# Two stacks of multi-branch attention, convolution and delta-rule layers

A Trainium2 kernel in Tile, and a series of changes to it. Each change is traced through the code, then its result is given.

The kernel keeps 256 tokens of width 1024 in `x_t` and runs `first_layer` and `second_layer` blocks, each of which adds its branches back through `residual`. `load_unit` supplies weights as a high and a low part, and `gemm_a` sums three products of such parts in `pg` banks; smaller products go through `pm` banks. `PLACE` maps each tile made by `slot` to an SBUF tag with one buffer, in most cases shared by several tiles, and Tile gives a tile that buffer at its first write and orders all engines by its own semaphores. In `second_layer`, `inverse` builds the inverse of I − N by doubling block sizes from 1 to 64, and `delta` applies it to the values. `put_y` gathers four 512-column outputs in `yh` and `yl`, which the last `gemm_a` calls read.

## The inputs

The reference program's inputs, by name, type and shape:

~~~text
x: float32 [1, 256, 1024]
positions: int32 [1, 256]
g_mix: float32 [2, 1024]
w_in: float32 [2, 1024, 10052]
b_gate: float32 [2, 4096]
g_qa: float32 [2, 128]
g_ka: float32 [2, 128]
g_kidx: float32 [2, 64]
w_oa: float32 [2, 512, 1024]
cb_conv_w: float32 [2, 31, 512]
cb_conv_b: float32 [2, 512]
cb_ln_g: float32 [2, 512]
cb_ln_b: float32 [2, 512]
w_ob: float32 [2, 512, 1024]
cc_conv_w: float32 [2, 3, 512]
w_oc: float32 [2, 512, 1024]
w_od: float32 [2, 512, 1024]
w_merge: float32 [2, 1024, 1024]
g_ffn: float32 [2, 1024]
w_ffn_gate: float32 [2, 1024, 2816]
w_ffn_up: float32 [2, 1024, 2816]
ffn_conv_w: float32 [2, 3, 2816]
w_ffn_down: float32 [2, 2816, 1024]
norm_w_2: float32 [2, 1024]
w_in_2: float32 [2, 1024, 3752]
mla_q_norm_2: float32 [2, 256]
mla_w_uq_2: float32 [2, 256, 384]
mla_kv_norm_2: float32 [2, 128]
mla_w_ukv_2: float32 [2, 128, 512]
gdn_conv_w_2: float32 [2, 4, 1536]
gdn_A_log_2: float32 [2, 4]
gdn_dt_bias_2: float32 [2, 4]
gdn_norm_w_2: float32 [2, 128]
w_out_2: float32 [2, 1024, 1024]
t5_table_2: float32 [32, 4]
final_norm_w_2: float32 [1024]
~~~

## The kernel

This version passes the check below. Parts that the changes do not touch are left out, as marked.

~~~python
import math
from contextlib import ExitStack
import numpy as np
import concourse.bass as bass
import concourse.tile as tile
from concourse import mybir
from concourse._compat import with_exitstack
F32 = mybir.dt.float32
F32R = mybir.dt.float32r
BF16 = mybir.dt.bfloat16
I32 = mybir.dt.int32
U8 = mybir.dt.uint8
AF = mybir.ActivationFunctionType
ALU = mybir.AluOpType
AX = mybir.AxisListType
P = 128
S = 256
NT = S // P
D = 1024
KD = D // P
L = 2
H = 4
DFF = 2816
NF = DFF // P
TAPS = 31
EPS = 1e-6
NEG = -1.0e30
UNIT = 2048
def _plan_first():
    u = []
    def a_type(key, arr, kt, ranges):
        k = 0
        while k < kt:
            kc = min(4, kt - k)
            u.append((key, arr, k, kc, ranges))
            k += kc
# ... lines 37 to 66 left out
    def one(key, arr, kt, kc, ranges):
        for k in range(0, kt, kc):
            u.append((key, arr, k, kc, ranges))
# ... lines 70 to 85 left out
def _index(plan):
    d = {}
    for i, (key, arr, k0, kc, ranges) in enumerate(plan):
        mult = len(arr) if isinstance(arr, tuple) else 1
        n = mult * sum(b - a for a, b in ranges)
        d.setdefault(key, []).append((i, kc, n))
    return d
# ... lines 93 to 95 left out
    def __init__(self, *items):
        self.at, self.n = {}, 0
        for name, n in items:
            self.at[name] = (self.n, self.n + n)
            self.n += n
    def __call__(self, name):
        return self.at[name]
# ... lines 103 to 109 left out
CST = _Cols(
# ... lines 111 to 114 left out
LEVELS = (1, 2, 4, 8, 16, 32, 64)
def _constants():
    f = np.float32
    c = np.zeros((P, CST.n), f)
    def put(name, v):
        a, b = CST(name)
        c[: v.shape[0], a:b] = v
# ... lines 122 to 134 left out
    put("m_sjt", np.concatenate([sjt, z], 1))
    inv = np.float32(500000.0) ** (-(np.arange(16, dtype=f) * f(2.0)) / f(32))
    put("inv_freq", np.broadcast_to(inv.astype(f), (P, 16)))
    inv2 = f(1.0) / (f(10000.0) ** (np.arange(0, 32, 2, dtype=f) / f(32)))
    ang = (np.arange(S, dtype=f)[:, None] * inv2[None, :]).astype(f)
    for nm, fn in (("cos2", np.cos), ("sin2", np.sin)):
        t = fn(ang.astype(np.float64)).astype(f).reshape(NT, P, 1, 16).transpose(1, 0, 2, 3)
        put(nm, np.broadcast_to(t, (P, NT, H, 16)).reshape(P, -1))
    dist = np.maximum(255 - np.arange(384), 0)
    nf = np.maximum(dist, 1).astype(f)
# ... lines 145 to 147 left out
    oh[bucket, np.arange(384)] = 1.0
    put("onehot", oh)
    lv = np.zeros((P, len(LEVELS), P), np.float32)
    for n, s in enumerate(LEVELS):
        same = (i[:, None] // (2 * s)) == (i[None, :] // (2 * s))
        low = ((i[:, None] // s) % 2 == 1) & ((i[None, :] // s) % 2 == 0) & same
        lv[:, n] = low if n else low.T
    return c, lv.reshape(P, -1)
def lay_out(inp):
    inp = {k: np.asarray(v) for k, v in inp.items()}
    out = {}
    def pack(plan):
        w = np.zeros((L, len(plan), P, UNIT), np.float32)
        for l in range(L):
            for i, (key, arr, k0, kc, ranges) in enumerate(plan):
                srcs = arr if isinstance(arr, tuple) else (arr,)
                o = 0
                n = len(srcs) * sum(b - a for a, b in ranges)
                dst = w[l, i, :, : kc * n].reshape(P, kc, n)
                for s in srcs:
                    for a, b in ranges:
                        blk = inp[s][l, k0 * P:(k0 + kc) * P, a:b]
                        dst[:, :, o:o + b - a] = blk.reshape(kc, P, b - a).transpose(1, 0, 2)
                        o += b - a
        return w
# ... lines 173 to 176 left out
    def feat(v):
        return v.reshape(-1, P).T
# ... lines 179 to 181 left out
    for l in range(L):
        def put(dst, cols, name, v):
            a, b = cols(name)
            dst[l, :, a:b] = v
        def taps(name):
            w = inp[name][l]
            return w.reshape(w.shape[0], -1, P).transpose(2, 1, 0).reshape(P, -1)
# ... lines 189 to 202 left out
        put(p2, PAR2, "kvn", feat(inp["mla_kv_norm_2"][l]))
        put(p2, PAR2, "conv", taps("gdn_conv_w_2"))
        put(p2, PAR2, "gnw", feat(inp["gdn_norm_w_2"][l]))
        put(p2, PAR2, "alog", inp["gdn_A_log_2"][l][None])
# ... lines 207 to 213 left out
    out["fnorm"] = np.ascontiguousarray(inp["final_norm_w_2"].reshape(1, D))
    out["cst"], out["lvl"] = _constants()
    return out
@with_exitstack
def kernel_body(ctx: ExitStack, tc: tile.TileContext, ins, out, n1=L, n2=L, final=True):
    nc = tc.nc
    PS = bass.MemoryType.PSUM
    cp = ctx.enter_context(tc.tile_pool(name="cp", bufs=1))
    wp = ctx.enter_context(tc.tile_pool(name="wp", bufs=1))
    ap_ = ctx.enter_context(tc.tile_pool(name="acts", bufs=1))
    sp = ctx.enter_context(tc.tile_pool(name="slots", bufs=1))
    tp = ctx.enter_context(tc.tile_pool(name="small", bufs=4))
    psg = ctx.enter_context(tc.tile_pool(name="psg", bufs=4, space=PS))
    psm = ctx.enter_context(tc.tile_pool(name="psm", bufs=4, space=PS))
    dp = ctx.enter_context(tc.tile_pool(name="dram", bufs=1, space=bass.MemoryType.DRAM))
    vec, act, pe, pool = nc.vector, nc.scalar, nc.tensor, nc.gpsimd
    uid = [0]
    def nm(base):
        uid[0] += 1
        return f"{base}_{uid[0]}"
    def slot(base, dtype=F32):
        where = PLACE[base]
        n = 512 if where.startswith("h") else 1024
        return sp.tile([P, n], dtype, tag=where, name=nm(base), bufs=1)
    def pm(base="pm"):
        return psm.tile([P, 512], F32, tag="pm", name=nm(base))
    def pg(base="pg"):
        return psg.tile([P, 512], F32, tag="pg", name=nm(base))
    def small(shape, base="sm", dtype=F32, bufs=None):
        tag = "x".join(map(str, shape[1:])) if bufs is None else base
        return tp.tile(shape, dtype, tag=tag, name=nm(base), bufs=bufs or 4)
    def v3(t, a):
        return t.rearrange("p (a b) -> p a b", a=a)
    def f32(t):
        return t.bitcast(F32)
    def ident_act(o, i, scale=1.0, bias=0.0):
        act.activation(o, i, AF.Identity, bias=bias, scale=scale)
    def copy_act(o, i, scale=1.0):
        act.activation(o, i, AF.Copy, scale=scale)
    def tt(o, a, b, op):
        vec.tensor_tensor(o, a, b, op)
    def stt(o, a, s, b, op0, op1):
        vec.scalar_tensor_tensor(o, a, s, b, op0, op1)
    def ts(o, a, s1, op0, s2=None, op1=None):
        if op1 is None:
            vec.tensor_scalar(o, a, s1, None, op0)
        else:
            vec.tensor_scalar(o, a, s1, s2, op0, op1)
    def mm(o, lhsT, rhs, start=True, stop=True):
        pe.matmul(o, lhsT, rhs, start=start, stop=stop)
    x_t = ap_.tile([P, NT, D], F32, name="x_t")
    cst = cp.tile([P, CST.n], F32, name="cst")
    lvl = cp.tile([P, len(LEVELS), P], U8, name="lvl")
    par1 = [cp.tile([P, PAR1.n], F32, name=f"par1_{l}") for l in range(L)]
    par2 = [cp.tile([P, PAR2.n], F32, name=f"par2_{l}") for l in range(L)]
    pos_i = cp.tile([P, NT], I32, name="pos_i")
# ... lines 270 to 274 left out
    def C(name, parts=P):
        a, b = CST(name)
        return cst[:parts, a:b]
# ... lines 278 to 287 left out
    def urgent():
        return tc.high_priority(offset=WPRI)
    def Q(par, cols, name):
        a, b = cols(name)
        return par[:, a:b]
    def rsqrt(v, n):
        y = small([P, n], "rs_y")
        h = small([P, n], "rs_h")
        ts(y.bitcast(I32), v.bitcast(I32), 1, ALU.logical_shift_right)
        ts(y.bitcast(I32), y.bitcast(I32), -1.0, ALU.mult, float(0x5F3759DF), ALU.add)
        for _ in range(3):
            tt(h, y, y, ALU.mult)
            stt(h, h, -0.5, v, ALU.mult, ALU.mult)
            stt(y, h, 1.5, y, ALU.add, ALU.mult)
        return y
    def rms_r(ss, n, dim, eps=EPS, mul=None):
        v = small([P, n], "rs_v")
        ts(v, ss, 1.0 / dim, ALU.mult, eps, ALU.add)
        y = rsqrt(v, n)
        if mul is not None:
            ts(y, y, float(mul), ALU.mult)
        return y
    def load_unit(arr, l, i, kc, n):
        with urgent():
            st = wp.tile([P, UNIT], F32, tag="st", name=nm("st"), bufs=3)
            hi = wp.tile([P, UNIT], F32R, tag="hi", name=nm("hi"), bufs=2)
            lo = wp.tile([P, UNIT], F32R, tag="lo", name=nm("lo"), bufs=2)
# ... lines 315 to 320 left out
    def gemm_a(arr, l, key, xh, xl, ps=None, part=None):
        ps = ps or [pg(), pg()]
        k0 = 0
        plan = (INDEX1 if arr == "w1" else INDEX2)[key]
        kt = sum(kc for _, kc, _ in plan)
        for i, (at, kc, n) in enumerate(plan):
            if part in (None, i):
                wh, wl = load_unit(arr, l, at, kc, n)
                for tb in range(NT):
                    o = ps[tb][:, :n]
                    t0 = slice(tb * P, tb * P + P)
                    for k in range(kc):
                        a, b = xh(k0 + k)[:, t0], xl(k0 + k)[:, t0]
                        mm(o, a, wh[:, k, :], start=(k0 + k == 0), stop=False)
                        mm(o, a, wl[:, k, :], start=False, stop=False)
                        mm(o, b, wh[:, k, :], start=False, stop=(k0 + k == kt - 1))
            k0 += kc
        return ps
    def gemm_b(arr, l, key, xh, xl):
# ... lines 340 to 352 left out
        return res
    def split(src, base):
        hi, lo = slot(base + "h", F32R), slot(base + "l", F32R)
        copy_act(hi, src)
        tt(lo, src, f32(hi), ALU.subtract)
        return hi, lo
    def feat_k(t):
        return lambda k: t[:, k * S:(k + 1) * S]
    def quad_k(ts_):
        return lambda k: ts_[k // 4][:, (k % 4) * S:(k % 4 + 1) * S]
# ... lines 363 to 365 left out
    phase = {"n": 0}
    def split_T(src, g, ks, oh, ol):
        for k0 in range(ks[0], ks[0] + len(ks), 2):
            ps = pm()
# ... lines 370 to 395 left out
    def begin():
        g = gains[phase["n"]]
        phase["n"] += 1
        ss = phase["ss"]
        uh, ul = phase["u"]
        with urgent():
            st_ = small([P, NT], "ssum")
            tt(st_, ss[:, 0:NT], ss[:, NT:2 * NT], ALU.add)
            r = small([P, NT], "rx", bufs=2)
            vec.tensor_copy(r, rms_r(st_, NT, D))
            if g is None:
                return r, None, None
            xn = [slot(f"xn{tb}") for tb in range(NT)]
            for tb in range(NT):
                ts(xn[tb], x_t[:, tb, :], r[:, tb:tb + 1], ALU.mult)
            hh = ap_.tile([P, KD * S], F32R, tag="hh", name=nm("hh"))
            hl = ap_.tile([P, KD * S], F32R, tag="hl", name=nm("hl"))
            split_T(lambda tb: xn[tb], g, range(KD), feat_k(hh), feat_k(hl))
        return r, (quad_k(uh), quad_k(ul)), (feat_k(hh), feat_k(hl))
    def bcast_tok(col):
        p_ = pm()
        for tb in range(NT):
            mm(p_[:, tb * P:(tb + 1) * P], col[:, tb:tb + 1].to_broadcast([P, P]), ident)
        return p_[:, :S]
    def residual(ps, i):
        with urgent():
            for tb in range(NT):
                xs = x_t[:, tb, i * 512:(i + 1) * 512]
                tt(xs, xs, ps[tb], ALU.add)
        prep_half(i)
    def softmax_T(logits, addend, scale, pre=""):
        pT0, pT1 = slot(pre + "pT0"), slot(pre + "pT1")
        pT0v = v3(pT0, H)
        pT1v = v3(pT1[:, :H * P], H)
        lvs = []
        for tb in range(NT):
            W = P * (tb + 1)
            lv_ = slot(f"{pre}lt{tb}")[:, :H * W].rearrange("p (h w) -> p h w", h=H)
            lvs.append(lv_)
            for hs in (slice(0, H, 2), slice(1, H, 2)):
                ps = pm()
                pv = ps[:, :2 * W].rearrange("p (h w) -> p h w", h=2)
                for j in range(2):
                    logits(pv[:, j, :], hs.start + 2 * j, tb, W)
                tt(lv_[:, hs, :], pv, addend(tb, hs, W), ALU.add)
        for tb, lv_ in enumerate(lvs):
            mx = small([P, H], "mx")
            vec.tensor_reduce(mx, lv_, AX.X, ALU.max)
            nb = small([P, H], "nb")
            ts(nb, mx, -scale, ALU.mult)
            sm = small([P, H], "sum")
            for h in range(H):
                act.activation(lv_[:, h, :], lv_[:, h, :], AF.Exp, bias=nb[:, h:h + 1],
                               scale=scale, accum_out=sm[:, h:h + 1])
            rc = small([P, H], "rc")
            vec.reciprocal(rc, sm)
            for h in range(H):
                ts(lv_[:, h, :], lv_[:, h, :], rc[:, h:h + 1], ALU.mult)
        for tb, lv_ in enumerate(lvs):
            for sb in range(tb + 1):
                ps = pm()
                for h in range(H):
                    pe.transpose(ps[:, h * P:(h + 1) * P], lv_[:, h, sb * P:(sb + 1) * P], ident)
                dst = pT0v[:, :, tb * P:(tb + 1) * P] if sb == 0 else pT1v
                copy_act(dst, v3(ps, H))
        return pT0v, pT1v
    def pv_T(o, h, p0, p1, v):
        mm(o[:, 0:P], v(0), p0[:, h, 0:P])
        mm(o[:, P:S], v(0), p0[:, h, P:S], start=True, stop=False)
        mm(o[:, P:S], v(1), p1[:, h, :], start=False, stop=True)
    def rope(t1, t2, c, s, sh):
        n = sh[1] * sh[2] * sh[3]
        def tmp():
            return small([P, n], "rp", bufs=4).rearrange(
                "p (a b c) -> p a b c", a=sh[1], b=sh[2])
        a, b, e, f = tmp(), tmp(), tmp(), tmp()
        tt(a, t1, c, ALU.mult)
        tt(b, t2, s, ALU.mult)
        tt(e, t2, c, ALU.mult)
        tt(f, t1, s, ALU.mult)
        tt(t1, a, b, ALU.subtract)
        tt(t2, e, f, ALU.add)
    cosR = cp.tile([P, NT, H, 16], F32, name="cosR")
    sinR = cp.tile([P, NT, H, 16], F32, name="sinR")
# ... lines 480 to 513 left out
    def first_layer(l):
        par = par1[l]
        def W(name):
            return Q(par, PAR1, name)
# ... lines 518 to 527 left out
        QI = slot("QI")[:, :NT * 6 * 64].rearrange("p (t h d) -> p t h d", t=NT, h=6)
# ... lines 529 to 588 left out
        def glu_unit(i):
            p_ = gemm_b("w1", l, f"glu{i}", xh, xl)[0]
            with urgent():
                th = small([P, S], "row", bufs=4)
                act.activation(th, p_[:, S:2 * S], AF.Tanh, scale=0.5)
                stt(gluv[:, i, :], th, 1.0, p_[:, 0:S], ALU.add, ALU.mult)
        def conv_b(i, k0, k1):
            for k in range(k0, k1):
                sh = k
                w = cbw[:, i, TAPS - 1 - k:TAPS - k]
                if k == 0:
                    ts(cv[:, i, :], gluv[:, i, :], w, ALU.mult)
                else:
                    stt(cv[:, i, sh:], gluv[:, i, :S - sh], w, cv[:, i, sh:], ALU.mult, ALU.add)
        def qk_raw(key, xh, xl, scale):
            ps = gemm_a("w1", l, key, xh, xl)
            raw = slot("raw" + key)
            with urgent():
                for tb in range(NT):
                    ident_act(raw[:, tb * 512:(tb + 1) * 512], ps[tb], scale=scale(tb))
            return raw
        def qk_part(raw, key, gname):
# ... lines 611 to 621 left out
            T = slot(key + "T")
# ... lines 623 to 645 left out
        def gb_unit(i):
            p_ = gemm_b("w1", l, f"gb{i}", xh, xl)[0]
            with urgent():
                tt(cc[:, i * 512:(i + 1) * 512], cc[:, i * 512:(i + 1) * 512], p_, ALU.mult)
        def feat_major(key, sc_):
            t = slot(key + "T")
            for i in range(2):
                p_ = gemm_b("w1", l, f"{key}{i}", xh, xl)[0]
                with urgent():
                    copy_act(t[:, i * 512:(i + 1) * 512], p_, scale=sc_)
            return v3(t, H)
        def token_major(key):
            ps = gemm_a("w1", l, key, xh, xl)
            t = slot(key)
            with urgent():
                for tb in range(NT):
                    copy_act(t[:, tb * 512:(tb + 1) * 512], ps[tb])
            return v3(t, NT)
        def conv_out():
            for i in range(4):
                ident_act(cv[:, i, :], cv[:, i, :], scale=0.5, bias=W("cb_b")[:, i:i + 1])
            def mean(src):
                p_ = pm()
                for tb in range(NT):
                    for i in range(4):
                        mm(p_[:, tb:tb + 1], src[:, i, tb * P:(tb + 1) * P], ones[:, 0:1],
                           start=(i == 0), stop=(i == 3))
                return p_
# ... lines 674 to 689 left out
        def stick():
# ... lines 691 to 730 left out
            return heads_out(z0v, z1v, m["sv"], "yd")
        def heads_out(p0, p1, v, base):
            hi, lo = slot(base + "h", F32R), slot(base + "l", F32R)
            for h2 in range(2):
# ... lines 735 to 743 left out
        def dsa():
            def lg(o, h, tb, Wd):
                mm(o, m["qT"][:, h, tb * P:(tb + 1) * P], m["kT"][:, h, 0:Wd])
            p0, p1 = softmax_T(
                lg, lambda tb, hs, Wd: sel[tb].unsqueeze(1).to_broadcast([P, 2, Wd]),
                128 ** -0.5)
            return heads_out(p0, p1, m["av"], "ya")
        merged = [slot(f"mg{i}") for i in range(2)]
        nth = [0]
        def branch(b, key, yh, yl, first, last):
            th = [slot(f"gth{(2 * nth[0] + i) % 4}") for i in range(2)]
            nth[0] += 1
            for i in range(4):
                p_ = gemm_b("w1", l, f"gate{4 * b + i}", xh, xl)[0]
                for j in range(2):
                    c = 8 * b + 2 * i + j
                    o = ((i % 2) * 2 + j) * S
                    with urgent():
                        act.activation(th[i // 2][:, o:o + S], p_[:, j * S:(j + 1) * S], AF.Tanh,
                                       scale=0.5, bias=hbg[:, c:c + 1])
            y = yh() if yl is None else (yh, yl)
            for i in range(2):
                res = gemm_b("w1", l, f"{key}{i}", feat_k(y[0]), feat_k(y[1]))
                for j, p_ in enumerate(res):
                    t_ = th[i][:, j * 512:(j + 1) * 512]
                    m_ = merged[i][:, j * 512:(j + 1) * 512]
                    with urgent():
                        if first:
                            stt(m_, t_, 1.0, p_, ALU.add, ALU.mult)
                        else:
                            stt(t_, t_, 1.0, p_, ALU.add, ALU.mult)
                            tt(m_, m_, t_, ALU.add)
                        if last:
                            sl = slice((2 * i + j) * 512, (2 * i + j + 1) * 512)
                            copy_act(mh[:, sl], m_, scale=0.5)
                            stt(ml[:, sl], m_, 0.5, f32(mh[:, sl]), ALU.mult, ALU.subtract)
        def merged_parts():
            return (ap_.tile([P, KD * S], F32R, tag="hh", name=nm("mh")),
                    ap_.tile([P, KD * S], F32R, tag="hl", name=nm("ml")))
        m = {}
        steps = {
# ... lines 785 to 794 left out
            "glu": lambda: [glu_unit(i) for i in range(4)],
            "conv": lambda: [conv_b(i, 0, TAPS) for i in range(4)],
            "conv0": lambda: conv_b(0, 0, TAPS),
            "conv1": lambda: conv_b(1, 0, TAPS),
# ... lines 799 to 801 left out
            "yc": lambda: split(cc, "yc"),
            "yb": conv_out, "yd": stick, "ya": dsa,
        }
        branches = {"a": (0, "w_oa"), "b": (1, "w_ob"), "c": (2, "w_oc"), "d": (3, "w_od")}
        todo = ORDER1.split()
        outs = [t for t in todo if t.startswith("br_")]
        for t in todo:
            if t.startswith("br_"):
                if t == outs[-1]:
                    mh, ml = merged_parts()
                b, key = branches[t[3]]
                y = m["y" + t[3]]
                branch(b, key, y[0], y[1], t == outs[0], t == outs[-1])
            else:
                m[t] = steps[t]()
        for i in range(2):
            residual(gemm_a("w1", l, f"merge{i}", feat_k(mh), feat_k(ml)), i)
        r, (uh, ul), (xh, xl) = begin()
        rb = small([P, S], "row", bufs=4)
        with urgent():
            copy_act(rb, bcast_tok(r))
        n_early = 2
        fw = v3(W("ffn_w"), NF)
        ah = [slot(f"ah{i}", F32R) for i in range(6)]
        al = [slot(f"al{i}", F32R) for i in range(6)]
        for i in range(NF):
            if i < n_early:
                p0 = gemm_b("w1", l, f"ffn{i}", uh, ul)[0]
                p_ = small([P, 512], "th5", bufs=2)
                tt(v3(p_, 2), v3(p0, 2), rb.unsqueeze(1).to_broadcast([P, 2, S]), ALU.mult)
            else:
                p_ = gemm_b("w1", l, f"ffn{i}", xh, xl)[0]
            g_, u_ = p_[:, 0:S], p_[:, S:2 * S]
            a = small([P, S], "row", bufs=4)
            th = small([P, S], "row", bufs=4)
            ident_act(a, g_, scale=fw[:, i, 2:3])
            for k in (1, 2):
                stt(a[:, k:], g_[:, :S - k], fw[:, i, 2 - k:3 - k], a[:, k:], ALU.mult, ALU.add)
# ... lines 840 to 848 left out
    def t5_bias():
# ... lines 850 to 855 left out
        scr = dp.tile([H, 384], F32, name="t5_scr")
# ... lines 857 to 860 left out
        b1 = cp.tile([P, H, S], F32, name="bias_t1")
# ... lines 862 to 867 left out
    def second_layer(l):
        par = par2[l]
        def W(name):
            return Q(par, PAR2, name)
# ... lines 872 to 880 left out
        def scaled(key, o, n):
            ps = gemm_a("w2", l, key, uh, ul)
            for tb in range(NT):
                with urgent():
                    ident_act(o(tb), ps[tb][:, :n], scale=r[:, tb:tb + 1])
        def moba_v():
            m["cv"] = v3(slot("cvt")[:, :512], NT)
            scaled("cv", lambda tb: m["cv"][:, tb, :], S)
        def decay():
            ba = small([P, NT, 8], "ba", bufs=1)
            vec.tensor_copy(ba, mcv[:, :, 416:424])
# ... lines 892 to 915 left out
            for h in range(H):
                p_ = pm()
                ga, gb = (g_[:, tb, h:h + 1].to_broadcast([P, P]) for tb in range(NT))
                mm(p_[:, 0:P], ga, tri_le)
                mm(p_[:, P:S], ga, ones, start=True, stop=False)
# ... lines 921 to 923 left out
                stt(D1v[:, h, :], p_[:, P:S], gc[:, 1, h:h + 1], C("m_jt")[:, 0:P],
                    ALU.subtract, ALU.add)
            act.activation(D0, D0, AF.Exp)
            act.activation(D1[:, :512], D1[:, :512], AF.Exp)
            m.update(beta=beta, nbeta=nbeta, D0=D0v, D1=D1v)
        def mla_qkv():
            ssm = small([P, NT, 2], "ssm")
            jk = small([P, 512], "junk", BF16, bufs=1)
            for tb in range(NT):
                act.activation(jk[:, :256], mcv[:, tb, 0:256], AF.Square,
                               accum_out=ssm[:, tb, 0:1])
                act.activation(jk[:, :128], mcv[:, tb, 256:384], AF.Square,
                               accum_out=ssm[:, tb, 1:2])
            vv = small([P, NT, 2], "ssv")
            ts(vv[:, :, 0:1], ssm[:, :, 0:1], 1.0 / 256.0, ALU.mult, EPS, ALU.add)
            ts(vv[:, :, 1:2], ssm[:, :, 1:2], 1.0 / 128.0, ALU.mult, EPS, ALU.add)
            rm = rsqrt(vv.rearrange("p a b -> p (a b)"), 4)
            cT = slot("cT")
            pa, pb = pm(), pm()
            for tb in range(NT):
                for k in range(3):
                    o = (pa[:, k * S + tb * P:k * S + tb * P + P] if k < 2
                         else pb[:, tb * P:tb * P + P])
                    pe.transpose(o, mcv[:, tb, k * P:(k + 1) * P], ident)
            for k in range(2):
                ident_act(cT[:, k * S:(k + 1) * S], pa[:, k * S:(k + 1) * S],
                          scale=W("qn")[:, k:k + 1])
            ident_act(cT[:, 2 * S:3 * S], pb[:, :S], scale=W("kvn"))
            q96, k96, mv = slot("q96"), slot("k96"), slot("mv")
            q96v = q96[:, :NT * 384].rearrange("p (t h d) -> p t h d", t=NT, h=H)
            k96v = k96[:, :NT * 384].rearrange("p (t h d) -> p t h d", t=NT, h=H)
            mvv = mv[:, :512].rearrange("p (t h d) -> p t h d", t=NT, h=H)
            for tb in range(NT):
                p_ = pm()
                for k in range(2):
                    mm(p_[:, :384], cT[:, k * S + tb * P:k * S + tb * P + P],
                       wuq[:, k * 384:(k + 1) * 384], start=(k == 0), stop=(k == 1))
                rq, rk = rm[:, 2 * tb:2 * tb + 1], rm[:, 2 * tb + 1:2 * tb + 2]
                ident_act(q96[:, tb * 384:(tb + 1) * 384], p_[:, :384], scale=rq)
                p_ = pm()
                mm(p_, cT[:, 2 * S + tb * P:2 * S + tb * P + P], wukv[:, :512])
                pv_ = v3(p_, H)
                ident_act(k96v[:, tb, :, 0:64], pv_[:, :, 0:64], scale=rk)
                ident_act(mvv[:, tb, :, :], pv_[:, :, 64:128], scale=rk)
            c2 = C("cos2").rearrange("p (t h d) -> p t h d", t=NT, h=H)
            s2 = C("sin2").rearrange("p (t h d) -> p t h d", t=NT, h=H)
            rope(q96v[:, :, :, 64:80], q96v[:, :, :, 80:96], c2, s2, [P, NT, H, 16])
            kr = mcv[:, :, 384:416].unsqueeze(2)
            rope(kr[:, :, :, 0:16], kr[:, :, :, 16:32], c2[:, :, 0:1, :], s2[:, :, 0:1, :],
                 [P, NT, 1, 16])
            for h in range(H):
                vec.tensor_copy(k96v[:, :, h, 64:96], mcv[:, :, 384:416])
            qT6, kT6 = slot("qT6"), slot("kT6")
            for src, dst in ((q96v, qT6), (k96v, kT6)):
                dv = v3(dst, H)
                for tb in range(NT):
                    p_ = pm()
                    for h in range(H):
                        pe.transpose(p_[:96, h * P:(h + 1) * P], src[:, tb, h, :], ident)
                    copy_act(dv[:96, :, tb * P:(tb + 1) * P], v3(p_[:96, :], H))
            m.update(q6=v3(qT6, H), k6=v3(kT6, H), mv=mvv)
        def mla():
            def lg(o, h, tb, Wd):
                mm(o, m["q6"][:96, h, tb * P:(tb + 1) * P], m["k6"][:96, h, 0:Wd])
            def ad(tb, hs, Wd):
                t = C("m_tok_diag") if tb == 0 else C("m_tok")
                return t.unsqueeze(1).to_broadcast([P, 2, Wd])
            p0, p1 = softmax_T(lg, ad, 96 ** -0.5, "m")
            narrow_out(p0, p1, lambda sb, h: m["mv"][:, sb, h, :], gts[:, :512], 0)
        def narrow_out(p0, p1, v, g, c0):
            p_ = pm()
            for h in range(H):
                o = 64 * (h % 2)
                j = h // 2
                pv_T(p_[o:o + 64, j * S:(j + 1) * S], h, p0, p1, lambda sb, h=h: v(sb, h))
            y = small([P, 512], "th5", bufs=2)
            stt(y, p_, 0.5, g, ALU.mult, ALU.mult)
            put_y(y, c0, 512)
        def moba_qk():
            cqk = slot("cqk")
            m["cq"], m["ck"] = v3(cqk[:, :512], 2), v3(cqk[:, 512:], 2)
            for key, o, sc_ in (("cq", cqk[:, :512], 0.125), ("ck", cqk[:, 512:], 1.0)):
                p_ = gemm_b("w2", l, key, xh, xl)[0]
                with urgent():
                    copy_act(o, p_, scale=sc_)
        def moba():
            def lg(o, h, tb, Wd):
                r_ = slice(64 * (h % 2), 64 * (h % 2) + 64)
                mm(o, m["cq"][r_, h // 2, tb * P:(tb + 1) * P], m["ck"][r_, h // 2, 0:Wd])
            p0, p1 = softmax_T(lg, lambda tb, hs, Wd: bias2["b"][tb][:, hs, :], 1.0, "c")
            narrow_out(p0, p1, lambda sb, h: m["cv"][:, sb, h * 64:(h + 1) * 64],
                       gts[:, 512:], 512)
        cw = v3(W("conv"), 12)
        def conv4(key, f0):
            t = slot(key + "T")
            dst = v3(t, H)
            for i in range(2):
                p_ = gemm_b("w2", l, f"{key}{i}", xh, xl)[0]
                th = small([P, 512], "th5", bufs=2)
                for j in range(2):
                    w = cw[:, f0 + 2 * i + j, :]
                    o = dst[:, 2 * i + j, :]
                    pj = p_[:, j * S:(j + 1) * S]
                    with urgent():
                        ident_act(o, pj, scale=w[:, 3:4])
                        for k in (1, 2, 3):
                            stt(o[:, k:], pj[:, :S - k], w[:, 3 - k:4 - k], o[:, k:],
                                ALU.mult, ALU.add)
                dv = dst[:, 2 * i:2 * i + 2, :]
                act.activation(v3(th, 2), dv, AF.Tanh, scale=0.5)
                stt(dv, v3(th, 2), 1.0, dv, ALU.add, ALU.mult)
            return dst
        def squares(src, where):
            sq = slot(where)
            act.activation(v3(sq, H), src, AF.Square)
            p_ = pm()
            for tb in range(NT):
# ... lines 1041 to 1043 left out
            return p_[:, :NT * H]
        def heads_bcast(r_, h2):
            p_ = pm()
            for j in range(2):
                for tb in range(NT):
                    c = tb * H + 2 * h2 + j
                    mm(p_[:, j * S + tb * P:j * S + tb * P + P],
                       r_[:, c:c + 1].to_broadcast([P, P]), ident)
            return p_
# ... lines 1053 to 1076 left out
        def v_tok():
            vt = slot("vt")
            m["vt"] = v3(vt, NT)
            for tb in range(NT):
# ... lines 1081 to 1084 left out
                kl = m["klen"][:, tb * H:(tb + 1) * H].unsqueeze(2).to_broadcast([P, H, P])
                tt(v3(m["vt"][:, tb, :], H), v3(p_, H), kl, ALU.mult)
        def products():
            kT, qT, beta, nbeta = m["gk"], m["gq"], m["beta"], m["nbeta"]
            Nt, N01, A0, A1 = slot("Nt"), slot("N01"), slot("A0"), slot("A1")
            Nv = Nt.rearrange("p (b h t) -> p b h t", b=NT, h=H)
            N01v, A0v, A1v = v3(N01[:, :512], H), v3(A0, H), v3(A1[:, :512], H)
            for h in range(H):
                D0, D1 = m["D0"][:, h, :], m["D1"][:, h, :]
                p_ = pm()
                mm(p_[:, 0:S], kT[:, h, 0:P], kT[:, h, :])
                mm(p_[:, S:2 * S], kT[:, h, 0:P], qT[:, h, :])
                nb = nbeta[:, 0, h:h + 1]
                stt(Nv[:, 0, h, :], p_[:, 0:P], nb, D0[:, 0:P], ALU.mult, ALU.mult)
                stt(N01v[:, h, :], p_[:, P:S], nb, D0[:, P:S], ALU.mult, ALU.mult)
                stt(A0v[:, h, :], p_[:, S:2 * S], beta[:, 0, h:h + 1], D0, ALU.mult, ALU.mult)
                p_ = pm()
                mm(p_[:, 0:P], kT[:, h, P:S], kT[:, h, P:S])
                mm(p_[:, P:S], kT[:, h, P:S], qT[:, h, P:S])
                stt(Nv[:, 1, h, :], p_[:, 0:P], nbeta[:, 1, h:h + 1], D1, ALU.mult, ALU.mult)
                stt(A1v[:, h, :], p_[:, P:S], beta[:, 1, h:h + 1], D1, ALU.mult, ALU.mult)
            m.update(N=v3(Nt, NT * H), N01=N01v, A0=A0v, A1=A1v)
        def inverse():
            U = NT * H
            G = 2
            X, Y, T = v3(slot("X"), U), v3(slot("Y"), U), v3(slot("T2")[:, :U * 64], U)
            N = m["N"]
            def low(t, s):
                return t.rearrange("p u (b k s) -> p u b k s", k=2, s=s)[:, :, :, 0, :]
            def group(n, op, f, dst):
                for u0 in range(0, U, G):
                    p_ = pm()
                    for u in range(G):
                        op(p_[:, u * n:(u + 1) * n], u0 + u)
                    f(dst[:, u0:u0 + G], p_[:, :G * n].rearrange("p (u n) -> p u n", u=G))
            def flip(src, dst):
                group(P, lambda o, u: pe.transpose(o, src[:, u, :], ident), copy_act, dst)
            vec.tensor_copy(Y, ident.unsqueeze(1).to_broadcast([P, U, P]))
            vec.copy_predicated(Y, lvl[:, 0:1, :].to_broadcast([P, U, P]), N)
            flip(Y, X)
            for n in range(1, len(LEVELS) - 1):
                s = LEVELS[n]
                nb = P // (2 * s)
                xs = low(X, s)
                msk = low(lvl[:, n:n + 1, :], s)[:, 0].unsqueeze(1).to_broadcast([P, G, nb, s])
                def blocks(t):
                    return t.rearrange("p (b s) -> p b s", s=s)
                group(64, lambda o, u: mm(blocks(o), N[:, u, :], xs[:, u]), copy_act, T)
                group(64, lambda o, u: mm(o, Y[:, u, :], T[:, u, :]),
                      lambda o, i: vec.copy_predicated(
                          o, msk, i.rearrange("p u (b s) -> p u b s", s=s)), xs)
                flip(X, Y)
            lo_, hi_ = slice(0, 64), slice(64, P)
            for q in range(2):
                us = slice(4 * q, 4 * q + 4)
                p_ = pm()
                for u in range(4):
                    mm(p_[hi_, u * 64:u * 64 + 64], N[lo_, 4 * q + u, hi_], X[lo_, 4 * q + u, lo_])
                copy_act(T[hi_, us, :], v3(p_[hi_, :256], 4))
            for q in range(2):
                us = slice(4 * q, 4 * q + 4)
                p_ = pm()
                for u in range(4):
                    mm(p_[lo_, u * 64:u * 64 + 64], T[hi_, 4 * q + u, :], Y[hi_, 4 * q + u, hi_])
                copy_act(Y[lo_, us, hi_], v3(p_[lo_, :256], 4))
            m["Y"] = Y
        def delta():
            Y, vt = m["Y"], m["vt"]
            U0, U1 = slot("U0"), slot("U1")
            p_ = pm()
            for h in range(H):
                mm(p_[:, h * P:(h + 1) * P], Y[:, h, :], vt[:, 0, h * P:(h + 1) * P])
            copy_act(U0[:, :512], p_)
            p_ = pm()
            for h in range(H):
                mm(p_[:, h * P:(h + 1) * P], m["N01"][:, h, :], U0[:, h * P:(h + 1) * P])
            tt(U1[:, 512:], p_, vt[:, 1, :], ALU.add)
            p_ = pm()
            for h in range(H):
                mm(p_[:, h * P:(h + 1) * P], Y[:, 4 + h, :],
                   U1[:, 512 + h * P:512 + (h + 1) * P])
            copy_act(U1[:, :512], p_)
            og = slot("og")
            for h2 in range(2):
                p_ = pm()
                for j in range(2):
                    h = 2 * h2 + j
                    pv_T(p_[:, j * S:(j + 1) * S], h, m["A0"], m["A1"],
                         lambda sb, h=h: (U0, U1)[sb][:, h * P:(h + 1) * P])
                copy_act(og[:, h2 * 512:(h2 + 1) * 512], p_)
            vo = small([P, NT * H], "vo")
            ts(vo, squares(v3(og, H), "ogsq"), 1.0 / P, ALU.mult)
            tt(vo, vo, m["rq2"], ALU.mult)
            ts(vo, vo, EPS, ALU.add)
            tt(og, og, sz, ALU.mult)
            r_o = rsqrt(vo, NT * H)
            tt(r_o, r_o, m["rq"], ALU.mult)
            for h2 in range(2):
                p_ = heads_bcast(r_o, h2)
                sl = slice(h2 * 512, (h2 + 1) * 512)
                tt(og[:, sl], og[:, sl], p_, ALU.mult)
                put_y(og[:, sl], 1024 + h2 * 512, 512)
        gts, sz = slot("gts"), slot("sz")
        def silu2(key, dst):
            p_ = gemm_b("w2", l, key, xh, xl)[0]
            with urgent():
                act.activation(dst, p_, AF.Tanh, scale=0.5)
                stt(dst, dst, 1.0, p_, ALU.add, ALU.mult)
        def gz():
            for i in range(2):
                silu2(f"gz{i}", sz[:, i * 512:(i + 1) * 512])
            ts(sz, sz, W("gnw"), ALU.mult)
        yh, yl = {}, {}
        def put_y(t, c0, n):
            for c in range(c0, c0 + n, 512):
                i, sl = c // 1024, slice(c % 1024, c % 1024 + 512)
                if i not in yh:
                    yh[i], yl[i] = slot(f"yh{i}", F32R), slot(f"yl{i}", F32R)
                s_ = t[:, c - c0:c - c0 + 512]
                copy_act(yh[i][:, sl], s_)
                tt(yl[i][:, sl], s_, f32(yh[i][:, sl]), ALU.subtract)
        steps = {
            "mix": lambda: scaled("mix", lambda tb: mcv[:, tb, :], 424),
            "cv": moba_v, "decay": decay, "mlaqkv": mla_qkv, "mla": mla,
            "cqk": moba_qk, "moba": moba,
            "gk": lambda: m.update(gk=conv4("gk", 4)),
            "gq": lambda: m.update(gq=conv4("gq", 0)),
            "gv": lambda: m.update(gv=conv4("gv", 8)),
            "kn": k_lengths,
            "qn": q_lengths,
            "vt": v_tok, "prod": products, "inv": inverse, "delta": delta,
            "mgate": lambda: silu2("mgate", gts[:, :512]),
            "cgate": lambda: silu2("cgate", gts[:, 512:]),
            "gz": gz,
        }
        for t in ORDER2.split():
            steps[t]()
        ps = [[pg(), pg()] for _ in range(2)]
        for k in range(2):
            for i in range(2):
                gemm_a("w2", l, f"out{i}", quad_k(yh), quad_k(yl), ps[i], k)
                if k == 1:
                    residual(ps[i], i)
# ... lines 1228 to 1235 left out
    if final:
# ... lines 1237 to 1239 left out
        for tb in range(NT):
            o = slot(f"o{tb}")
            stt(o, x_t[:, tb, :], r[:, tb:tb + 1], fw, ALU.mult, ALU.mult)
            nc.sync.dma_start(out[tb * P:(tb + 1) * P, :], o)
    else:
        for tb in range(NT):
            nc.sync.dma_start(out[tb * P:(tb + 1) * P, :], x_t[:, tb, :])
WPRI = 3000
def _place():
    d = {}
    def put(text):
        for item in text.split():
            name, where = item.split(":")
            d[name] = where
    put("uh0:0 uh1:1 ul0:2 ul1:3 xn0:4 xn1:5 lvf:18 fnw:0 o0:1 o1:2")
    put("QI:6 rawaq:7 rawak:8 av:9 glu:10 sqT:11 skT:12 sv:13 cc:14 selm:15 lt0:16 lt1:17")
    put("yah:18 yal:19 cacc:0 aqT:1 akT:2 qkiT:3 rel:4 sc:5 sq:6 pT0:4 pT1:5")
    put("z0:16 a0:17 z1:h0 a1:h1 ydh:7 ydl:8 ych:4 ycl:5 ybh:18 ybl:19 mg0:15 mg1:6")
    put("gth0:1 gth1:2 gth2:9 gth3:3 lsq:11 lth:12")
    put("ah0:7 ah1:8 ah2:9 ah3:10 ah4:11 ah5:12 al0:13 al1:14 al2:16 al3:17 al4:18 al5:19")
    put("t5e:h2 hk:20 mc:6 cvt:h3 mv:h4 gkT:8 gqT:9 gvT:10 cqk:20 gts:12 sz:13")
    put("yh0:14 yh1:15 yl0:16 yl1:17 wuq:18 wukv:19 cT:7 q96:11 k96:0 qT6:1 kT6:2")
    put("D0:15 D1:h0 N01:h1 A0:0 A1:h2 gsq:17 ogsq:5 X:16 Y:4 T2:5 Nt:18 vt:19 U0:9 U1:10 og:8")
    put("mlt0:3 mlt1:6 mpT0:7 mpT1:11 clt0:3 clt1:6 cpT0:7 cpT1:11")
    return d
PLACE = _place()
ORDER2 = ("mix cv decay mlaqkv gk kn gq qn prod inv gv vt cqk mgate gz cgate mla moba delta")
ORDER1 = ("aq glu ak av sel0 qT sel1 kT ya sqT skT sv yd cc yc conv yb br_a br_d br_c br_b")
def kernel(**inputs):
    import concourse.bacc as _bacc
    from concourse.bass_utils import run_bass_kernel_spmd as _run
    nc = _bacc.Bacc("TRN2", target_bir_lowering=False, num_devices=1)
    arrays = {f"in_{k}_dram": v for k, v in lay_out(inputs).items()}
    ins = {}
    for name, a in arrays.items():
        ins[name[3:-5]] = nc.dram_tensor(
            name, a.shape, mybir.dt.from_np(a.dtype), kind="ExternalInput").ap()
    out = nc.dram_tensor("out_0_dram", (S, D), F32, kind="ExternalOutput").ap()
    with tile.TileContext(nc) as tc:
        kernel_body(tc, ins, out)
    r = _run(nc, [arrays], core_ids=[0])
    return r.results[0]["out_0_dram"].reshape(1, S, D)
~~~

## The check

Each version is built for the chip and then run in the instruction-level simulator with its race detector on. The run must end, and the outputs must be finite and agree with the reference within bounds. A version can fail by a data race (a PSUM bank conflict among them), a semaphore race, a deadlock, NaN or inf, wrong values, a read of memory that it has not written, or a refusal by the build. The simulator fills memory that was never written with NaN and refuses most reads of bytes that still belong to an earlier tile. Tile gives a tile its slot at its first write; tiles of one tag take their slots in the order in which the code first writes them, while other ready work may be reordered; a deadlock over slots is found when the kernel is built.

## Change 1, to the kernel above

~~~diff
--- before.py
+++ after.py
@@ -241,7 +241,8 @@
         return psg.tile([P, 512], F32, tag="pg", name=nm(base))
     def small(shape, base="sm", dtype=F32, bufs=None):
         tag = "x".join(map(str, shape[1:])) if bufs is None else base
-        return tp.tile(shape, dtype, tag=tag, name=nm(base), bufs=bufs or 4)
+        bufs = bufs or (8 if np.prod(shape[1:]) <= 16 else 4)
+        return tp.tile(shape, dtype, tag=tag, name=nm(base), bufs=bufs)
     def v3(t, a):
         return t.rearrange("p (a b) -> p a b", a=a)
     def f32(t):
~~~

The change gives `small` tiles of at most 16 elements per partition eight buffers by default instead of four, leaving larger tiles and calls that pass `bufs` as they were. Two things are to be checked: whether all tiles sharing one tag in `tp` ask for the same buffer count, and whether the added slots fit in SBUF beside the other pools.

`tag` is formed before `bufs` is reassigned, so a call without `bufs` is still tagged by `shape[1:]`, and the new count is computed from that same `shape[1:]`. `mx`, `nb`, `sum` and `rc` share tag "4", have a product of 4 and all ask for 8; `ssm` and `ssv` share "2x2" and ask for 8. Calls that pass `bufs` are tagged by `base`: `rx` keeps 2, `row` 4, `th5` 2, `rp` 4. None of these names equals a tag made of digits. Each tag therefore has one count.

The slot pool holds 21 × 4 KiB and 5 × 2 KiB, `wp` 56 KiB, and `x_t`, `hh` and `hl` 24 KiB: 174 KiB, untouched. The Trainium skill, page "SBUF — State Buffer", gives about 208 KiB usable per partition. Four more slots of at most 16 fp32 values cost at most 256 bytes a tag; the printed tags "2", "4", "2x2" and "8" add 288 bytes of data together. That is small beside the 34 KiB left for the constants and `tp`, whose sizes are not all printed, in a layout that already builds.

A first write now has eight slots of its tag to find a free one among instead of four, so no wait is added.

Verdict: it passes the check.

Result: the version passed the check.

## Change 2, to the kernel above

~~~diff
--- before.py
+++ after.py
@@ -958,13 +958,12 @@
                 for k in range(2):
                     mm(p_[:, :384], cT[:, k * S + tb * P:k * S + tb * P + P],
                        wuq[:, k * 384:(k + 1) * 384], start=(k == 0), stop=(k == 1))
-                rq, rk = rm[:, 2 * tb:2 * tb + 1], rm[:, 2 * tb + 1:2 * tb + 2]
-                ident_act(q96[:, tb * 384:(tb + 1) * 384], p_[:, :384], scale=rq)
+                copy_act(q96[:, tb * 384:(tb + 1) * 384], p_[:, :384])
                 p_ = pm()
                 mm(p_, cT[:, 2 * S + tb * P:2 * S + tb * P + P], wukv[:, :512])
                 pv_ = v3(p_, H)
-                ident_act(k96v[:, tb, :, 0:64], pv_[:, :, 0:64], scale=rk)
-                ident_act(mvv[:, tb, :, :], pv_[:, :, 64:128], scale=rk)
+                copy_act(k96v[:, tb, :, 0:64], pv_[:, :, 0:64])
+                copy_act(mvv[:, tb, :, :], pv_[:, :, 64:128])
             c2 = C("cos2").rearrange("p (t h d) -> p t h d", t=NT, h=H)
             s2 = C("sin2").rearrange("p (t h d) -> p t h d", t=NT, h=H)
             rope(q96v[:, :, :, 64:80], q96v[:, :, :, 80:96], c2, s2, [P, NT, H, 16])
@@ -1012,7 +1011,7 @@
                 mm(o, m["cq"][r_, h // 2, tb * P:(tb + 1) * P], m["ck"][r_, h // 2, 0:Wd])
             p0, p1 = softmax_T(lg, lambda tb, hs, Wd: bias2["b"][tb][:, hs, :], 1.0, "c")
             narrow_out(p0, p1, lambda sb, h: m["cv"][:, sb, h * 64:(h + 1) * 64],
-                       gts[:, 512:], 512)
+                       gts[:, 512:], 1536)
         cw = v3(W("conv"), 12)
         def conv4(key, f0):
             t = slot(key + "T")
~~~

The change replaces the `rq` and `rk` scales in `mla_qkv` with plain copies and moves the column at which `moba` stores its output from 512 to 1536. Two things are to be checked: whether `q96`, `k96v` and `mvv` carry the normalisation held in `rm`, and whether every 512-column part of `yh` and `yl` receives its own branch's output before `gemm_a` reads it.

`rm` is read in `mla_qkv` only through `rq` and `rk`, and both are gone. `cT` carries `W("qn")` and `W("kvn")` but nothing from `rm`, so `q96`, `k96v[:, tb, :, 0:64]` and `mvv` are left unnormalised. That is a fault of values, which would appear only when the outputs are compared.

`put_y` uses `c // 1024` and `c % 1024`. `mla` at 0 fills columns 0–511 of `yh0` and `yl0`. `moba` at 1536 fills columns 512–1023 of `yh1` and `yl1`, which `delta` overwrites, since it stores at 1024 and 1536. No call starts at 512.

`yh0` takes tag 14 at the `put_y` of `mla`, but its columns 512–1023 still hold `al1`, placed in tag 14 by `first_layer`. In the final `gemm_a`, `quad_k(yh)` at k tile 2 gives `yh0[:, 512:768]`, and `mm(o, a, wh[:, k, :], ...)` reads it before `b` reads `yl0`. This read of an earlier tile's bytes ends the run before any comparison. A chip would multiply the stale `al1` numbers.

Verdict: it reads memory that it has not written, or goes out of bounds.

Result: the version read memory that it had not written, or went out of bounds.

~~~text
RuntimeError: Attempt to read data for sbuf tensor yh0_1505_12358 (id: 1123) accessed memory that's potentially conflicting with
  - al1_1051_8927 (line 237, id: 824)
~~~

## Change 3, to the kernel above

~~~diff
--- before.py
+++ after.py
@@ -1106,47 +1106,34 @@
             m.update(N=v3(Nt, NT * H), N01=N01v, A0=A0v, A1=A1v)
         def inverse():
             U = NT * H
-            G = 2
-            X, Y, T = v3(slot("X"), U), v3(slot("Y"), U), v3(slot("T2")[:, :U * 64], U)
+            Y, T, Lo = v3(slot("Y"), U), v3(slot("T2"), U), v3(slot("Lo"), U)
             N = m["N"]
-            def low(t, s):
-                return t.rearrange("p u (b k s) -> p u b k s", k=2, s=s)[:, :, :, 0, :]
-            def group(n, op, f, dst):
-                for u0 in range(0, U, G):
-                    p_ = pm()
-                    for u in range(G):
-                        op(p_[:, u * n:(u + 1) * n], u0 + u)
-                    f(dst[:, u0:u0 + G], p_[:, :G * n].rearrange("p (u n) -> p u n", u=G))
-            def flip(src, dst):
-                group(P, lambda o, u: pe.transpose(o, src[:, u, :], ident), copy_act, dst)
+            pool.memset(T, 0.0)
+            def half(t, s, k):
+                return t.rearrange("p u (b k s) -> p u b k s", k=2, s=s)[:, :, :, k, :]
             vec.tensor_copy(Y, ident.unsqueeze(1).to_broadcast([P, U, P]))
             vec.copy_predicated(Y, lvl[:, 0:1, :].to_broadcast([P, U, P]), N)
-            flip(Y, X)
-            for n in range(1, len(LEVELS) - 1):
+            for q in range(2):
+                p_ = pm()
+                for u in range(4):
+                    pe.transpose(p_[:, u * P:(u + 1) * P], N[:, 4 * q + u, :], ident)
+                copy_act(Lo[:, 4 * q:4 * q + 4, :], v3(p_, 4))
+            for n in range(1, len(LEVELS)):
                 s = LEVELS[n]
-                nb = P // (2 * s)
-                xs = low(X, s)
-                msk = low(lvl[:, n:n + 1, :], s)[:, 0].unsqueeze(1).to_broadcast([P, G, nb, s])
-                def blocks(t):
-                    return t.rearrange("p (b s) -> p b s", s=s)
-                group(64, lambda o, u: mm(blocks(o), N[:, u, :], xs[:, u]), copy_act, T)
-                group(64, lambda o, u: mm(o, Y[:, u, :], T[:, u, :]),
-                      lambda o, i: vec.copy_predicated(
-                          o, msk, i.rearrange("p u (b s) -> p u b s", s=s)), xs)
-                flip(X, Y)
-            lo_, hi_ = slice(0, 64), slice(64, P)
-            for q in range(2):
-                us = slice(4 * q, 4 * q + 4)
-                p_ = pm()
-                for u in range(4):
-                    mm(p_[hi_, u * 64:u * 64 + 64], N[lo_, 4 * q + u, hi_], X[lo_, 4 * q + u, lo_])
-                copy_act(T[hi_, us, :], v3(p_[hi_, :256], 4))
-            for q in range(2):
-                us = slice(4 * q, 4 * q + 4)
-                p_ = pm()
-                for u in range(4):
-                    mm(p_[lo_, u * 64:u * 64 + 64], T[hi_, 4 * q + u, :], Y[hi_, 4 * q + u, hi_])
-                copy_act(Y[lo_, us, hi_], v3(p_[lo_, :256], 4))
+                lo, ys, tl = half(Lo, s, 0), half(Y, s, 1), half(T, s, 0)
+                msk = half(lvl[:, n:n + 1, :], s, 1)[:, 0].unsqueeze(1)
+                def four(lhs, rhs, q):
+                    p_ = pm()
+                    for u in range(4):
+                        o = p_[:, u * 64:(u + 1) * 64].rearrange("p (b s) -> p b s", s=s)
+                        mm(o, lhs[:, 4 * q + u, :], rhs[:, 4 * q + u])
+                    return p_[:, :256].rearrange("p (u b s) -> p u b s", u=4, s=s)
+                for q in range(2):
+                    copy_act(tl[:, 4 * q:4 * q + 4], four(Y, lo, q))
+                for q in range(2):
+                    vec.copy_predicated(ys[:, 4 * q:4 * q + 4],
+                                        msk.to_broadcast([P, 4, P // (2 * s), s]),
+                                        four(T, ys, q))
             m["Y"] = Y
         def delta():
             Y, vt = m["Y"], m["vt"]
@@ -1182,7 +1169,7 @@
             for h2 in range(2):
                 p_ = heads_bcast(r_o, h2)
                 sl = slice(h2 * 512, (h2 + 1) * 512)
-                tt(og[:, sl], og[:, sl], p_, ALU.mult)
+                stt(og[:, sl], og[:, sl], 1.0, p_, ALU.mult, ALU.mult)
                 put_y(og[:, sl], 1024 + h2 * 512, 512)
         gts, sz = slot("gts"), slot("sz")
         def silu2(key, dst):
@@ -1259,7 +1246,7 @@
     put("ah0:7 ah1:8 ah2:9 ah3:10 ah4:11 ah5:12 al0:13 al1:14 al2:16 al3:17 al4:18 al5:19")
     put("t5e:h2 hk:20 mc:6 cvt:h3 mv:h4 gkT:8 gqT:9 gvT:10 cqk:20 gts:12 sz:13")
     put("yh0:14 yh1:15 yl0:16 yl1:17 wuq:18 wukv:19 cT:7 q96:11 k96:0 qT6:1 kT6:2")
-    put("D0:15 D1:h0 N01:h1 A0:0 A1:h2 gsq:17 ogsq:5 X:16 Y:4 T2:5 Nt:18 vt:19 U0:9 U1:10 og:8")
+    put("D0:15 D1:h0 N01:h1 A0:0 A1:h2 gsq:17 ogsq:5 Lo:16 Y:4 T2:5 Nt:18 vt:19 U0:9 U1:10 og:8")
     put("mlt0:3 mlt1:6 mpT0:7 mpT1:11 clt0:3 clt1:6 cpT0:7 cpT1:11")
     return d
 PLACE = _place()
~~~

The change rewrites `inverse` to update `Y` level by level using `Lo` and a zeroed `T`, without `X`, and writes one product in `delta` with `stt`. Two things are to be checked: whether the rows of `four(T, ys, q)` that are kept depend only on columns of `T` written at that level, and whether `msk` selects the entries of `ys` each level must fill.

A matmul computes `lhsT.T @ rhs`, as the Trainium skill states on "TensorE: Matmul & The Clock Gate", so row r of `four(T, ys, q)` comes from column r of `T`. `tl` rewrites the columns in even blocks of size s, on all 128 partitions, before `four(T, ys, q)`. Filling the upper part of `Y` needs rows in even blocks, so those rows use only columns of that level. This place holds.

For n ≥ 1, `lv[:, n]` is `low`: 1 where the partition is in an odd block and the column in an even one. `msk` is `half(..., s, 1)`, the columns in odd blocks: 2, 3, 6, 7 and so on for s = 2. `low` is 0 in all of them, so `copy_predicated` copies nothing at any of the six levels.

`Y` keeps only the identity and the level-0 pairs. `Y[0,2]` should be N02 + N01·N12 and stays 0, and `delta` multiplies `vt` by this `Y`. A second fault, the factor order of `four(Y, lo, q)`, stays hidden because nothing is stored. The `stt` with 1.0 is the same product. The outputs are wrong.

Verdict: it gives wrong values.

Result: the version gave wrong values.

~~~text
output 0 (1, 256, 1024): relative error 2.589e-01 (under 2e-2 is asked for); farthest at (0, 123, 473): -8.690910339355469 for -3.1446805000305176
~~~

## Change 4, to the kernel above

~~~diff
--- before.py
+++ after.py
@@ -151,7 +151,7 @@
     for n, s in enumerate(LEVELS):
         same = (i[:, None] // (2 * s)) == (i[None, :] // (2 * s))
         low = ((i[:, None] // s) % 2 == 1) & ((i[None, :] // s) % 2 == 0) & same
-        lv[:, n] = low if n else low.T
+        lv[:, n] = low.T
     return c, lv.reshape(P, -1)
 def lay_out(inp):
     inp = {k: np.asarray(v) for k, v in inp.items()}
~~~

The change stores the transposed mask `low.T` in `lv` for every level, where before only level 0 was transposed. Two things are to be checked: whether `msk`, read through `low` from `lvl`, marks the entries of `xs` that each level from 1 on must replace, and whether the closing 64-wide step in `inverse` receives `X` and `Y` with all smaller levels applied.

`low.T` is 1 where the partition lies in an even block of size s and the column in the odd block of the same pair. In `inverse`, the helper `low(t, s)` takes index 0 of `k`, the columns in even blocks: 0, 1, 4, 5 and so on for s = 2. The stored mask is 0 in every such column, so `msk` is all zero for n = 1 to 5. Level 0 is unaffected: it uses all columns and was transposed already.

`copy_predicated` into `xs` thus leaves `X` as `flip(Y, X)` made it, and each `flip(X, Y)` returns the same 2×2 blocks to `Y`. The closing step uses no mask: it forms `T` from `N[lo_, ..., hi_]` and `X[lo_, ..., lo_]`, then writes `Y[lo_, us, hi_]`. Both its factors lack levels 2 to 32, so that quarter is wrong too.

Inside the diagonal quarters, `Y[0,2]` should be N02 + N01·N12 and stays 0. `delta` applies this `Y` to `vt`, and the error reaches `put_y` and the outputs.

Verdict: it gives wrong values.

Result: the version gave wrong values.

~~~text
output 0 (1, 256, 1024): relative error 2.584e-01 (under 2e-2 is asked for); farthest at (0, 123, 473): -8.690932273864746 for -3.1446805000305176
~~~

## Change 5, to the kernel above

~~~diff
--- before.py
+++ after.py
@@ -151,7 +151,7 @@
     for n, s in enumerate(LEVELS):
         same = (i[:, None] // (2 * s)) == (i[None, :] // (2 * s))
         low = ((i[:, None] // s) % 2 == 1) & ((i[None, :] // s) % 2 == 0) & same
-        lv[:, n] = low if n else low.T
+        lv[:, n] = low.T
     return c, lv.reshape(P, -1)
 def lay_out(inp):
     inp = {k: np.asarray(v) for k, v in inp.items()}
@@ -1106,47 +1106,34 @@
             m.update(N=v3(Nt, NT * H), N01=N01v, A0=A0v, A1=A1v)
         def inverse():
             U = NT * H
-            G = 2
-            X, Y, T = v3(slot("X"), U), v3(slot("Y"), U), v3(slot("T2")[:, :U * 64], U)
+            Y, T, Lo = v3(slot("Y"), U), v3(slot("T2"), U), v3(slot("Lo"), U)
             N = m["N"]
-            def low(t, s):
-                return t.rearrange("p u (b k s) -> p u b k s", k=2, s=s)[:, :, :, 0, :]
-            def group(n, op, f, dst):
-                for u0 in range(0, U, G):
-                    p_ = pm()
-                    for u in range(G):
-                        op(p_[:, u * n:(u + 1) * n], u0 + u)
-                    f(dst[:, u0:u0 + G], p_[:, :G * n].rearrange("p (u n) -> p u n", u=G))
-            def flip(src, dst):
-                group(P, lambda o, u: pe.transpose(o, src[:, u, :], ident), copy_act, dst)
+            pool.memset(T, 0.0)
+            def half(t, s, k):
+                return t.rearrange("p u (b k s) -> p u b k s", k=2, s=s)[:, :, :, k, :]
             vec.tensor_copy(Y, ident.unsqueeze(1).to_broadcast([P, U, P]))
             vec.copy_predicated(Y, lvl[:, 0:1, :].to_broadcast([P, U, P]), N)
-            flip(Y, X)
-            for n in range(1, len(LEVELS) - 1):
+            for q in range(2):
+                p_ = pm()
+                for u in range(4):
+                    pe.transpose(p_[:, u * P:(u + 1) * P], N[:, 4 * q + u, :], ident)
+                copy_act(Lo[:, 4 * q:4 * q + 4, :], v3(p_, 4))
+            for n in range(1, len(LEVELS)):
                 s = LEVELS[n]
-                nb = P // (2 * s)
-                xs = low(X, s)
-                msk = low(lvl[:, n:n + 1, :], s)[:, 0].unsqueeze(1).to_broadcast([P, G, nb, s])
-                def blocks(t):
-                    return t.rearrange("p (b s) -> p b s", s=s)
-                group(64, lambda o, u: mm(blocks(o), N[:, u, :], xs[:, u]), copy_act, T)
-                group(64, lambda o, u: mm(o, Y[:, u, :], T[:, u, :]),
-                      lambda o, i: vec.copy_predicated(
-                          o, msk, i.rearrange("p u (b s) -> p u b s", s=s)), xs)
-                flip(X, Y)
-            lo_, hi_ = slice(0, 64), slice(64, P)
-            for q in range(2):
-                us = slice(4 * q, 4 * q + 4)
-                p_ = pm()
-                for u in range(4):
-                    mm(p_[hi_, u * 64:u * 64 + 64], N[lo_, 4 * q + u, hi_], X[lo_, 4 * q + u, lo_])
-                copy_act(T[hi_, us, :], v3(p_[hi_, :256], 4))
-            for q in range(2):
-                us = slice(4 * q, 4 * q + 4)
-                p_ = pm()
-                for u in range(4):
-                    mm(p_[lo_, u * 64:u * 64 + 64], T[hi_, 4 * q + u, :], Y[hi_, 4 * q + u, hi_])
-                copy_act(Y[lo_, us, hi_], v3(p_[lo_, :256], 4))
+                lo, ys, tl = half(Lo, s, 0), half(Y, s, 1), half(T, s, 0)
+                msk = half(lvl[:, n:n + 1, :], s, 1)[:, 0].unsqueeze(1)
+                def four(lhs, rhs, q):
+                    p_ = pm()
+                    for u in range(4):
+                        o = p_[:, u * 64:(u + 1) * 64].rearrange("p (b s) -> p b s", s=s)
+                        mm(o, lhs[:, 4 * q + u, :], rhs[:, 4 * q + u])
+                    return p_[:, :256].rearrange("p (u b s) -> p u b s", u=4, s=s)
+                for q in range(2):
+                    copy_act(tl[:, 4 * q:4 * q + 4], four(Y, lo, q))
+                for q in range(2):
+                    vec.copy_predicated(ys[:, 4 * q:4 * q + 4],
+                                        msk.to_broadcast([P, 4, P // (2 * s), s]),
+                                        four(T, ys, q))
             m["Y"] = Y
         def delta():
             Y, vt = m["Y"], m["vt"]
@@ -1259,7 +1246,7 @@
     put("ah0:7 ah1:8 ah2:9 ah3:10 ah4:11 ah5:12 al0:13 al1:14 al2:16 al3:17 al4:18 al5:19")
     put("t5e:h2 hk:20 mc:6 cvt:h3 mv:h4 gkT:8 gqT:9 gvT:10 cqk:20 gts:12 sz:13")
     put("yh0:14 yh1:15 yl0:16 yl1:17 wuq:18 wukv:19 cT:7 q96:11 k96:0 qT6:1 kT6:2")
-    put("D0:15 D1:h0 N01:h1 A0:0 A1:h2 gsq:17 ogsq:5 X:16 Y:4 T2:5 Nt:18 vt:19 U0:9 U1:10 og:8")
+    put("D0:15 D1:h0 N01:h1 A0:0 A1:h2 gsq:17 ogsq:5 Lo:16 Y:4 T2:5 Nt:18 vt:19 U0:9 U1:10 og:8")
     put("mlt0:3 mlt1:6 mpT0:7 mpT1:11 clt0:3 clt1:6 cpT0:7 cpT1:11")
     return d
 PLACE = _place()
~~~

The change stores `low.T` masks for every level and rewrites `inverse` to update `Y` directly from `Lo` and a zeroed `T`, without `X`. Two things are to be checked: whether `msk` selects exactly the entries of `ys` that each level must fill, and whether values left in `T` by earlier levels reach only rows of `four(T, ys, q)` that `copy_predicated` discards.

`low.T` is 1 for a partition in an even block of size s and a column in the odd block of the same pair. `half(..., s, 1)` takes the columns in odd blocks, so `msk` keeps exactly the upper off-diagonal block of each pair. Row r of `four(T, ys, q)` comes from column r of `T`; kept rows lie in even blocks, and `tl` rewrites those columns at the same level. Older columns reach only discarded rows. Both places hold.

What remains is the product. The removed closing lines made `T` from `N[lo_, ..., hi_]` transposed times `X[lo_, ..., lo_]`, with `X` the transpose of `Y`, and so stored Y11·N12·Y22. The new `four(Y, lo, q)` is `Y` transposed times `Lo`, and `Lo` is `N` transposed. Its odd-block partitions hold Y22ᵀ·N12ᵀ, so `four(T, ys, q)` is N12·Y22·Y22.

At s = 2, `Y[0,2]` becomes N02 where N02 + N01·N12 is needed, and `Y[0,3]` becomes N03 + 2·N02·N23. Later levels build on these blocks, and `delta` applies the wrong `Y`.

Verdict: it gives wrong values.

Result: the version gave wrong values.

~~~text
output 0 (1, 256, 1024): relative error 1.158e-01 (under 2e-2 is asked for); farthest at (0, 154, 125): 1.2967478036880493 for -2.19545578956604
~~~

## Change 6, to the kernel above

~~~diff
--- before.py
+++ after.py
@@ -438,7 +438,6 @@
                 for j in range(2):
                     logits(pv[:, j, :], hs.start + 2 * j, tb, W)
                 tt(lv_[:, hs, :], pv, addend(tb, hs, W), ALU.add)
-        for tb, lv_ in enumerate(lvs):
             mx = small([P, H], "mx")
             vec.tensor_reduce(mx, lv_, AX.X, ALU.max)
             nb = small([P, H], "nb")
@@ -451,7 +450,6 @@
             vec.reciprocal(rc, sm)
             for h in range(H):
                 ts(lv_[:, h, :], lv_[:, h, :], rc[:, h:h + 1], ALU.mult)
-        for tb, lv_ in enumerate(lvs):
             for sb in range(tb + 1):
                 ps = pm()
                 for h in range(H):
@@ -938,6 +936,10 @@
             ts(vv[:, :, 0:1], ssm[:, :, 0:1], 1.0 / 256.0, ALU.mult, EPS, ALU.add)
             ts(vv[:, :, 1:2], ssm[:, :, 1:2], 1.0 / 128.0, ALU.mult, EPS, ALU.add)
             rm = rsqrt(vv.rearrange("p a b -> p (a b)"), 4)
+            for tb in range(NT):
+                ts(mcv[:, tb, 0:256], mcv[:, tb, 0:256], rm[:, 2 * tb:2 * tb + 1], ALU.mult)
+                ts(mcv[:, tb, 256:384], mcv[:, tb, 256:384], rm[:, 2 * tb + 1:2 * tb + 2],
+                   ALU.mult)
             cT = slot("cT")
             pa, pb = pm(), pm()
             for tb in range(NT):
~~~

The change merges the three `tb` loops of `softmax_T` into one and scales the first 384 columns of `mcv` by `rm` before they are transposed into `cT`. Two things are to be checked: whether writing `pT0v` for the first `tb` replaces nothing that the second's logits or addend read, and whether `q96`, `k96v` and `mvv` each receive their factor from `rm` exactly once.

`pT0v` is a tile of its own; for `mla` it is `mpT0`, tag 7, and for `moba` `cpT0`, tag 7. The logits of `mla` read `qT6` and `kT6` in tags 1 and 2 with constants as addend, and those of `moba` read `cqk` in tag 20. The two `lv_` tiles sit in different tags (3 and 6), and the first `tb` writes columns 0–127 of `pT0v`, the second 128–255. For these callers the merged loop computes the same probabilities.

`rm` holds four reciprocal roots, at 2·tb and 2·tb + 1. The new lines multiply `mcv` columns 0–255 by the first and 256–383 by the second, before the transposes into `cT`. The scales by `W("qn")` and `W("kvn")` and the matmuls with `wuq` and `wukv` are linear, so each factor is already in `p_`.

`ident_act` still applies `scale=rq` to `q96` and `scale=rk` to `k96v` and `mvv`. Queries carry rq², the 64 latent key columns and the values rk², while the rotary key columns 384–415 carry none. Wherever the roots differ from 1, the logits and values of `mla` are wrong.

Verdict: it gives wrong values.

Result: the version gave wrong values.

~~~text
output 0 (1, 256, 1024): relative error 8.033e-01 (under 2e-2 is asked for); farthest at (0, 242, 149): 3.5988988876342773 for -7.94247579574585
~~~
